# A change to a kernel

A Trainium2 kernel in Tile for eight cores. Each change is traced through the code before it is run; then its result is given, and at the end why.

## The inputs

From the reference program:

~~~python
D_MODEL = 1024
BATCH = 1
SEQ = 2048
DEPTH = 1
ATTN_HEADS = 16
ATTN_KV_HEADS = 4
HEAD_DIM = 64
ATTN_WIDTH = ATTN_HEADS * HEAD_DIM
KV_WIDTH = ATTN_KV_HEADS * HEAD_DIM
WINDOW = 128
BLOCK = 128
REL_BUCKETS = 32
REL_MAX_DIST = 128
SSM_EXPAND = 2
SSM_WIDTH = SSM_EXPAND * D_MODEL
SSM_HEAD_DIM = 64
SSM_HEADS = SSM_WIDTH // SSM_HEAD_DIM
SSM_GROUPS = 4
SSM_HEADS_PER_GROUP = SSM_HEADS // SSM_GROUPS
SSM_STATE = 128
CONV_WIDTH = 4
CHUNK = 128
XBC_WIDTH = SSM_WIDTH + 2 * SSM_GROUPS * SSM_STATE
DT_MIN = 0.001
DT_MAX = 0.1
N_BRANCH = 2
IN_WIDTH = ATTN_WIDTH + 2 * KV_WIDTH + ATTN_WIDTH + SSM_WIDTH + XBC_WIDTH + SSM_HEADS + N_BRANCH * D_MODEL
EPS = 1e-6
kernel_name = "hybrid_swa_sink_ssd_gated_merge"
_drawn_inputs = setup_float32
def setup_float32(seed: int = 0) -> dict:
    key = jax.random.key(0)
    ks = jax.random.split(key, 20)
    nrm = jax.random.normal
    L, D = DEPTH, D_MODEL
    dt0 = jnp.exp(jax.random.uniform(ks[12], (L, SSM_HEADS)) * (math.log(DT_MAX) - math.log(DT_MIN)) + math.log(DT_MIN))
    return {
        "x": nrm(ks[0], (BATCH, SEQ, D), jnp.float32),
        "c": nrm(ks[1], (BATCH, D), jnp.float32),
        "w_ada": nrm(ks[2], (L, D, 3 * D)) * (0.5 * D ** -0.5),
        "b_ada": 0.01 * nrm(ks[3], (L, 3 * D)),
        "norm_w": 1 + 0.02 * nrm(ks[4], (L, D)),
        "w_in": nrm(ks[5], (L, D, IN_WIDTH)) * D ** -0.5,
        "q_norm_w": 1 + 0.02 * nrm(ks[6], (L, HEAD_DIM)),
        "k_norm_w": 1 + 0.02 * nrm(ks[7], (L, HEAD_DIM)),
        "rel_bias": 0.5 * nrm(ks[8], (REL_BUCKETS, ATTN_HEADS)),
        "sinks": 0.5 * nrm(ks[9], (L, ATTN_HEADS)),
        "conv_w": nrm(ks[10], (L, CONV_WIDTH, XBC_WIDTH)) * CONV_WIDTH ** -0.5,
        "conv_b": 0.01 * nrm(ks[11], (L, XBC_WIDTH)),
        "dt_bias": dt0 + jnp.log(-jnp.expm1(-dt0)),
        "a_log": jnp.log(jax.random.uniform(ks[13], (L, SSM_HEADS), minval=1.0, maxval=16.0)),
        "d_skip": 1 + 0.1 * nrm(ks[14], (L, SSM_HEADS)),
        "ssm_norm_w": 1 + 0.02 * nrm(ks[15], (L, SSM_WIDTH)),
        "w_attn_proj": nrm(ks[16], (L, ATTN_WIDTH, D)) * ATTN_WIDTH ** -0.5,
        "w_ssm_proj": nrm(ks[17], (L, SSM_WIDTH, D)) * SSM_WIDTH ** -0.5,
        "w_out": nrm(ks[18], (L, D, D)) * D ** -0.5,
    }
def setup_float32(seed=0):
    import zlib
    import numpy as np
    out = dict(_drawn_inputs(seed))
    spreads = {}
    factors = {'b_ada': 8.0,
     'norm_w': 8.0,
     'q_norm_w': 8.0,
     'k_norm_w': 8.0,
     'rel_bias': 7.942,
     'sinks': 200.0,
     'conv_b': 64.0,
     'd_skip': 200.0,
     'ssm_norm_w': 200.0}
    for name, (base, spread) in spreads.items():
        noise = np.random.default_rng([zlib.crc32(name.encode()), seed]).standard_normal(out[name].shape)
        drawn = base * np.exp(spread * noise) if base else spread * noise
        out[name] = __import__('jax').numpy.asarray(drawn.astype(out[name].dtype))
    for name, factor in factors.items():
        out[name] = (out[name] * factor).astype(out[name].dtype)
    return out
def setup_inputs():
    return {k: jnp.asarray(v).astype(jnp.bfloat16) for k, v in setup_float32(0).items()}
~~~

## The kernel

This version passes the check below.

~~~python
import math
import numpy as np
import ml_dtypes
from concourse import mybir
import concourse.bass as bass
from concourse.masks import make_identity
from concourse.kernels.custom_comms.mesh import tile_mesh_allgather_device, tile_mesh_alltoall_device
F32 = mybir.dt.float32
BF = mybir.dt.bfloat16
AF = mybir.ActivationFunctionType
ALU = mybir.AluOpType
AX = mybir.AxisListType
EPS = 1e-6
GROUPS = [list(range(8))]
NEG = -1e30
C_Q, C_K, C_ZA, C_ZM, C_XBC, C_DT, C_G = 0, 1024, 1536, 2560, 4608, 7680, 7712
def input_shard_spec():
    ax = ("core_a", "core_b", "hbm")
    return {"w_ada": (None, None, ax), "b_ada": (None, ax)}
def _bucket(n):
    if n < 16:
        return n
    v = 16 + int(math.log(n / 16) / math.log(8.0) * 16)
    return min(v, 31)
from concourse.libnrt import PhysicalAddress, get_dma_mask_from_physical, logical_to_physical_core_id
def _ninc(arm):
    base = arm.logical - arm.logical % 8
    ph = [logical_to_physical_core_id(base + r, arm.node_id_4, trn_type="TRN2") for r in range(8)]
    return sum(bin(get_dma_mask_from_physical(p_, ph[0])).count("1") for p_ in ph)
def kernel(tc, ins, outs):
    nc = tc.nc
    V, S, T, G = nc.vector, nc.scalar, nc.tensor, nc.gpsimd
    ins = {k_: (v_[:, :, :] if len(v_.shape) == 3 else v_[:, :] if len(v_.shape) == 2 else v_[:]) for k_, v_ in ins.items()}
    x = ins["x"]
    w_in = ins["w_in"].rearrange("l (k p) n -> p (l k) n", p=128)
    w_at = ins["w_attn_proj"].rearrange("l (k p) n -> p (l k) n", p=128)
    w_ss = ins["w_ssm_proj"].rearrange("l (k p) n -> p (l k) n", p=128)
    w_ou = ins["w_out"].rearrange("l (k p) n -> p (l k) n", p=128)
    w_ada = ins["w_ada"].rearrange("l (k p) n -> p (l k) n", p=128)
    oh = np.zeros((128, 384), np.float32)
    for u in range(383):
        d = 255 - u
        if 0 <= d < 128:
            oh[_bucket(d), u] = 1.0
        else:
            oh[32, u] = NEG
    tri = np.triu(np.ones((128, 128), np.float32))
    bi = np.minimum(np.arange(128), np.where(np.arange(128) < 110, 128, 110 + (np.arange(128) - 110) // 2))
    cL = np.zeros((128, 128), np.float32)
    cR = np.zeros((128, 512), np.float32)
    cL[0:2] = 1.0
    for r in range(8):
        cR[2 + r, (r // 2) * 128:(r // 2 + 1) * 128] = 1.0
    for r in range(118):
        cL[10 + r] = -NEG * (bi > r)
        cR[10 + r] = np.tile(bi == r, 4)
    blk = np.kron(np.eye(2), np.ones((64, 64))) / 64.0
    eye = np.eye(128)
    cpk_np = np.concatenate([eye, eye[::-1], blk, tri, cL, oh, cR], axis=1)
    cpk_d = nc.inline_tensor(np.ascontiguousarray(cpk_np).astype(ml_dtypes.bfloat16), name="cpk_c")
    flag = np.ones((8, 128), np.float32)
    flag[0] = 0.0
    flag_d = nc.inline_tensor(flag, name="flag_c")
    bias_d = nc.dram_tensor("bias_scr", [16, 384], BF)
    ab_d = nc.dram_tensor("ab_scr", [2, 64, 256], BF)
    wait_d = nc.dram_tensor("wait_scr", [128, 3], F32)
    from contextlib import ExitStack
    with ExitStack() as es:
        es.enter_context(tc.manual_schedule(engines={nc.tensor.engine, nc.scalar.engine, nc.vector.engine, nc.sync.engine}))
        P = es.enter_context(tc.sbuf_pool(name="pers", bufs=1))
        R = es.enter_context(tc.sbuf_pool(name="ring", bufs=8))
        PS = es.enter_context(tc.psum_pool(name="ps", bufs=1))
        es1 = ExitStack()
        E1 = es1.enter_context(tc.sbuf_pool(name="ph1", bufs=1))
        def ps(tag, bufs, shape=(128, 512), dt=F32):
            return PS.tile(list(shape), dt, name=tag, tag=tag, bufs=bufs)
        def gps():
            return ps("g", 3)
        def tps():
            return ps("t", 2, (128, 1024), BF)
        S.preload_act_table_set("natural_log_exp_and_others")
        rowsC = P.tile([8, 128], BF, name="rowsC")
        nc.sync.dma_start(out=rowsC[:], in_=ins["c"].rearrange("b (k p) -> (b k) p", p=128))
        cpk = P.tile([128, 1536], BF, name="cpk")
        nc.scalar.dma_start(out=cpk[:, 0:128], in_=cpk_d[:, 0:128])
        wada = R.tile([128, 8, 384], BF, name="wada", tag="wch")
        nc.sync.dma_start(out=wada[:], in_=w_ada)
        pid = nc.sync.partition_id()
        xt = P.tile([128, 2, 1024], BF, name="xt")
        for t in range(2):
            nc.sync.dma_start(out=xt[:, t, :], in_=x[0, bass.ds(pid * 256 + t * 128, 128), :])
        xnh = R.tile([128, 4, 1024], BF, name="xnh", tag="wch")
        xh = xnh[:, 3, :]
        nc.sync.dma_start(out=xh, in_=x[0, bass.ds((pid * 256 + 1920) % 2048, 128), :])
        fl = P.tile([128, 1], F32, name="fl")
        nc.sync.dma_start(out=fl[:], in_=flag_d[bass.ds(pid, 1), :].rearrange("a p -> p a"))
        nc.sync.dma_start(out=cpk[:, 128:1536], in_=cpk_d[:, 128:1536])
        rowsB = P.tile([35, 128], BF, name="rowsB")
        nc.scalar.dma_start(out=rowsB[0:3, :], in_=ins["b_ada"].rearrange("b (k p) -> (b k) p", p=128))
        nc.scalar.dma_start(out=rowsB[3:11, :], in_=ins["norm_w"].rearrange("b (k p) -> (b k) p", p=128))
        nc.scalar.dma_start(out=rowsB[11:35, :], in_=ins["conv_b"].rearrange("b (k p) -> (b k) p", p=128))
        relb = E1.tile([33, 16], BF, name="relb")
        V.memset(relb[:], 1.0)
        G.dma_start(out=relb[0:32, :], in_=ins["rel_bias"])
        rowsA = E1.tile([98, 128], BF, name="rowsA")
        G.dma_start(out=rowsA[0:96, :], in_=ins["conv_w"].rearrange("l t (c p) -> (l t c) p", p=128))
        for r_, nm_ in ((96, "q_norm_w"), (97, "k_norm_w")):
            G.dma_start(out=rowsA[r_:r_ + 1, :].rearrange("p (a d) -> p a d", a=2), in_=ins[nm_].unsqueeze(1).to_broadcast([1, 2, 64]))
        def bcast_row(pool, name, ap, n):
            t = pool.tile([128, n], BF, name=name)
            G.dma_start(out=t[:], in_=(ap if len(ap.shape) == 2 else ap.unsqueeze(0)).to_broadcast([128, n]))
            return t
        dtb = bcast_row(P, "dtb", ins["dt_bias"], 32)
        alog = bcast_row(P, "alog", ins["a_log"], 32)
        snk = bcast_row(P, "snk", ins["sinks"], 16)
        dsk = bcast_row(P, "dsk", ins["d_skip"], 32)
        ident, flip, blk1, triB, cLt = (cpk[:, i * 128:(i + 1) * 128] for i in range(5))
        oht = cpk[0:33, 640:1024]
        cRt = cpk[:, 1024:1536]
        onesr = P.tile([1, 128], BF, name="onesr")
        V.memset(onesr[:], 1.0)
        ones32 = P.tile([128, 128], F32, name="ones32")
        V.memset(ones32[:], 1.0)
        epst = P.tile([128, 1], F32, name="epst")
        V.memset(epst[:], EPS)
        LT = P.tile([128, 16, 128], BF, name="LT", tag="LT", bufs=1)
        vx = E1.tile([128, 3, 4, 65], BF, name="vx")
        V.memset(vx[:], 1.0)
        def wcols(c):
            return w_in[:, :, c:c + 512]
        WL = [("kv", wcols(C_K)), ("q0", wcols(C_Q)), ("q1", wcols(C_Q + 512)), ("rr0", None), ("rr1", None)]
        zc = {"z%d" % c: wcols(C_ZM + c * 512 if c < 4 else C_ZA + (c - 4) * 512 if c < 6 else C_G + (c - 6) * 512) for c in range(10)}
        for nm_ in ("x4", "z6", "x5", "z7", "x0", "z8", "x1", "x2", "z9", "x3", "z4", "z5", "z0", "z1", "z2", "z3"):
            WL.append((nm_, zc[nm_] if nm_[0] == "z" else wcols(C_XBC + int(nm_[1]) * 512)))
        WL += [("a%d" % n, w_at[:, :, n * 512:(n + 1) * 512]) for n in range(2)]
        WL += [("s%d%d" % (kh, n), w_ss[:, kh * 8:(kh + 1) * 8, n * 512:(n + 1) * 512]) for n in range(2) for kh in range(2)]
        WL += [("o%d" % n, w_ou[:, :, n * 512:(n + 1) * 512]) for n in range(2)]
        W = {}
        wpos = [0]
        def ld(n=1):
            for _ in range(n):
                if wpos[0] >= len(WL):
                    return
                nm_, src_ = WL[wpos[0]]
                wpos[0] += 1
                if src_ is None:
                    W[nm_] = R.tile([128, 8, 512], BF, name="rr", tag="wch")
                    G.tensor_copy(W[nm_][:], cRt.unsqueeze(1).to_broadcast([128, 8, 512]))
                else:
                    W[nm_] = R.tile([128, 8, 512], BF, name="wch", tag="wch")
                    nc.sync.dma_start(out=W[nm_][:], in_=src_)
        pC = ps("s", 2, (128, 1024), BF)
        T.transpose(pC[:, 0:8], rowsC[:], ident[0:8, 0:8])
        cT = P.tile([128, 8], F32, name="cT")
        V.tensor_copy(cT[:], pC[:, 0:8])
        ce = P.tile([128, 8], F32, name="ce")
        S.activation(ce[:], cT[:], AF.Exp, scale=-1.0)
        V.tensor_scalar(ce[:], ce[:], 1.0, None, op0=ALU.add)
        V.reciprocal(ce[:], ce[:])
        cs = P.tile([128, 8], BF, name="cs")
        V.tensor_tensor(cs[:], ce[:], cT[:], op=ALU.mult)
        pB = ps("s", 2, (128, 1024), BF)
        T.transpose(pB[:, 0:35], rowsB[:], ident[0:35, 0:35])
        colB = P.tile([128, 35], F32, name="colB")
        V.tensor_copy(colB[:, 0:11], pB[:, 0:11])
        V.tensor_scalar(colB[:, 11:35], pB[:, 11:35], 0.5, None, op0=ALU.mult)
        mps = ps("v", 1)
        for j in range(3):
            for k in range(8):
                T.matmul(mps[:, j:j + 1], wada[:, k, j * 128:(j + 1) * 128], cs[:, k:k + 1], start=(k == 0), stop=(k == 7))
        mymod = P.tile([128, 3], F32, name="mymod")
        V.tensor_tensor(mymod[:], mps[:, 0:3], colB[:, 0:3], op=ALU.add)
        modT = P.tile([128, 8, 3], F32, name="modT")
        tile_mesh_allgather_device(tc, modT[:], mymod[:], "R p f -> S p R f", replica_groups=GROUPS)
        modc = modT[:].rearrange("p r f -> p (r f)")
        hT = P.tile([128, 8, 384], BF, name="hT")
        xall = [xt[:, 0, :], xt[:, 1, :], xh]
        ssx = P.tile([128, 3], F32, name="ssx")
        rsx = P.tile([128, 3], F32, name="rsx")
        S.activation(hT[:, 0:4, 0:256], xall[0].rearrange("p (a b) -> p a b", a=4), AF.Square, accum_out=ssx[:, 0:1])
        V.scalar_tensor_tensor(hT[:, 4:8, 0:256], xall[1].rearrange("p (a b) -> p a b", a=4), 1.0, xall[1].rearrange("p (a b) -> p a b", a=4), op0=ALU.mult, op1=ALU.mult, accum_out=ssx[:, 1:2])
        tpx = [tps(), tps(), ps("g", 3, (128, 1024), BF), ps("g", 3, (128, 1024), BF)]
        def xnorm(t):
            S.activation(rsx[:, t:t + 1], ssx[:, t:t + 1], AF.Ln, scale=1.0 / 1024, bias=epst[:])
            S.activation(rsx[:, t:t + 1], rsx[:, t:t + 1], AF.Exp, scale=-0.5)
            V.tensor_scalar(xnh[:, t, :], xall[t], rsx[:, t:t + 1], None, op0=ALU.mult)
        def xtr(t):
            for k in range(8):
                T.transpose(tpx[k // 4][:, (k % 4) * 256 + t * 128:(k % 4) * 256 + t * 128 + 128], xnh[:, t, k * 128:(k + 1) * 128], ident)
        xnorm(0)
        xtr(0)
        xnorm(1)
        S.activation(hT[:, 0:4, 0:256], xall[2].rearrange("p (a b) -> p a b", a=4), AF.Square, accum_out=ssx[:, 2:3])
        xtr(1)
        xnorm(2)
        for k in range(8):
            T.transpose(tpx[2 + k // 4][:, (k % 4) * 128:(k % 4 + 1) * 128], xnh[:, 2, k * 128:(k + 1) * 128], ident)
        wdt = P.tile([128, 8, 32], BF, name="wdt")
        nc.sync.dma_start(out=wdt[:], in_=w_in[:, :, C_DT:C_DT + 32])
        nc.sync.dma_start(out=wait_d[:, :], in_=mymod[:])
        ld(2)
        G.tensor_copy(LT[:], cLt.unsqueeze(1).to_broadcast([128, 16, 128]))
        g1 = P.tile([128, 8], F32, name="g1")
        V.scalar_tensor_tensor(g1[:], modc[:, 8:16], 1.0, colB[:, 3:11], op0=ALU.add, op1=ALU.mult)
        for kk in range(4):
            V.tensor_scalar(hT[:, kk, 128:384], tpx[0][:, kk * 256:kk * 256 + 256], g1[:, kk:kk + 1], modc[:, kk:kk + 1], op0=ALU.mult, op1=ALU.add)
            k = 4 + kk
            S.activation(hT[:, k, 128:384], tpx[1][:, kk * 256:kk * 256 + 256], AF.Identity, scale=g1[:, k:k + 1], bias=modc[:, k:k + 1])
        g1f = P.tile([128, 8], F32, name="g1f")
        V.tensor_scalar(g1f[:], g1[:], fl[:], None, op0=ALU.mult)
        sh1f = P.tile([128, 8], F32, name="sh1f")
        V.tensor_scalar(sh1f[:], modc[:, 0:8], fl[:], None, op0=ALU.mult)
        for kk in range(4):
            V.tensor_scalar(hT[:, kk, 0:128], tpx[2][:, kk * 128:(kk + 1) * 128], g1f[:, kk:kk + 1], sh1f[:, kk:kk + 1], op0=ALU.mult, op1=ALU.add)
            k = 4 + kk
            S.activation(hT[:, k, 0:128], tpx[3][:, kk * 128:(kk + 1) * 128], AF.Identity, scale=g1f[:, k:k + 1], bias=sh1f[:, k:k + 1])
        dps = ps("v", 1)
        for t in range(2):
            for k in range(8):
                T.matmul(dps[:, t * 32:t * 32 + 32], hT[:, k, 128 + t * 128:256 + t * 128], wdt[:, k, :], start=(k == 0), stop=(k == 7))
        bp = ps("s", 2)
        T.matmul(bp[0:16, 0:384], relb[:], oht, start=True, stop=True)
        bsm = E1.tile([16, 384], BF, name="bsm")
        V.tensor_copy(bsm[:], bp[0:16, 0:384])
        nc.scalar.dma_start(out=bias_d[:, :], in_=bsm[:])
        pA = ps("s", 2, (128, 1024), BF)
        T.transpose(pA[:, 0:98], rowsA[:], ident[0:98, 0:98])
        cw = P.tile([128, 98], F32, name="cw")
        V.tensor_scalar(cw[:, 0:96], pA[:, 0:96], 0.5, None, op0=ALU.mult)
        V.tensor_copy(cw[:, 96:98], pA[:, 96:98])
        wq8 = P.tile([128, 1], F32, name="wq8")
        V.tensor_scalar(wq8[:], cw[:, 96:97], 0.125, None, op0=ALU.mult)
        wk1 = cw[:, 97:98]
        fneg = P.tile([128, 1], F32, name="fneg")
        V.tensor_scalar(fneg[:], fl[:], 1.0, -NEG, op0=ALU.subtract, op1=ALU.mult)
        biasb = P.tile([128, 16, 256], BF, name="biasb", tag="bx", bufs=1)
        nc.sync.dma_start(out=biasb[:], in_=bass.AP(bias_d[:, :].tensor, 0, [[1, 128], [384, 16], [1, 256]]))
        ld(3)
        def sm(name, dt=F32, n=2):
            return P.tile([128, n, 32], dt, name=name)
        zdt, nzd, dt_, dtA, lnd = sm("zdt"), sm("nzd"), sm("dt_"), sm("dtA"), sm("lnd")
        Ac, tot, Ab, eA = sm("Ac"), sm("tot"), sm("Ab"), sm("eA", BF)
        w2, w2b = sm("w2", F32, 3), sm("w2b", BF, 3)
        dec0 = P.tile([128, 32], BF, name="dec0")
        tsum = P.tile([128, 32], F32, name="tsum")
        dect = P.tile([128, 32], F32, name="dect")
        eA1d = P.tile([128, 32], BF, name="eA1d")
        mine = P.tile([128, 8, 264], BF, name="mine")
        ea = P.tile([128, 32], F32, name="ea")
        ABs = E1.tile([64, 4, 128], BF, name="ABs")
        fl2 = lambda a: a[:].rearrange("p t h -> p (t h)")
        def dt1():
            V.tensor_tensor(zdt[:], dps[:, 0:64].rearrange("p (t h) -> p t h", t=2), dtb[:].unsqueeze(1).to_broadcast([128, 2, 32]), op=ALU.add)
            V.tensor_scalar(nzd[:], zdt[:], -1.0, None, op0=ALU.mult)
            V.tensor_tensor(nzd[:], nzd[:], zdt[:], op=ALU.min)
            S.activation(ea[:], alog[:], AF.Exp)
            S.activation(nzd[:], nzd[:], AF.Exp)
            S.activation(nzd[:], nzd[:], AF.Ln, bias=1.0)
            V.scalar_tensor_tensor(dt_[:], zdt[:], 0.0, nzd[:], op0=ALU.max, op1=ALU.add)
            V.tensor_tensor(dtA[:], dt_[:], ea[:].unsqueeze(1).to_broadcast([128, 2, 32]), op=ALU.mult)
            V.tensor_scalar(dtA[:], dtA[:], 60.0, None, op0=ALU.min)
            V.tensor_scalar(lnd[:], dt_[:], 1e-19, None, op0=ALU.max)
            S.activation(lnd[:], lnd[:], AF.Ln)
        def dt2():
            cps = ps("v", 1)
            T.matmul(cps[:, 0:64], triT[:], fl2(dtA), start=True, stop=True)
            T.matmul(cps[:, 64:128], ones32[:], fl2(dtA), start=True, stop=True)
            T.matmul(cps[0:64, 128:256], fl2(dtA), triT[:], start=True, stop=True)
            T.matmul(cps[0:64, 256:384], fl2(dtA), triT[:], start=True, stop=False)
            T.matmul(cps[0:64, 256:384], fl2(lnd), identf[:], start=False, stop=True)
            V.tensor_copy(ABs[:, 0, :], cps[0:64, 128:256])
            V.tensor_tensor(ABs[:, 1, :], cps[0:64, 128:256], ABs[:, 0, :], op=ALU.subtract)
            V.tensor_scalar(ABs[:, 2, :], cps[0:64, 256:384], -1.0, None, op0=ALU.mult)
            V.scalar_tensor_tensor(ABs[:, 3, :], cps[0:64, 256:384], -1.0, ABs[:, 2, :], op0=ALU.mult, op1=ALU.subtract)
            nc.scalar.dma_start(out=ab_d[:, :, :].rearrange("a h l -> h a l"), in_=ABs[:].rearrange("h (a s) l -> h a (s l)", a=2))
            V.tensor_copy(fl2(Ac), cps[:, 0:64])
            V.tensor_copy(fl2(tot), cps[:, 64:128])
        def dt3():
            V.tensor_tensor(Ab[:], Ac[:], lnd[:], op=ALU.add)
            V.tensor_tensor(w2[:, 0:2, :], Ab[:], tot[:], op=ALU.subtract)
            V.tensor_tensor(w2[:, 2, :], w2[:, 0, :], tot[:, 1, :], op=ALU.subtract)
            V.tensor_tensor(tsum[:], tot[:, 0, :], tot[:, 1, :], op=ALU.add)
            S.activation(eA[:], Ac[:], AF.Exp, scale=-1.0)
            S.activation(w2b[:], w2[:], AF.Exp)
            S.activation(dec0[:], tot[:, 0, :], AF.Exp, scale=-1.0)
            S.activation(dect[:], tsum[:], AF.Exp, scale=-1.0)
            abt = ab_d[:, :, :].tensor
            for t in range(2):
                nc.sync.dma_start(out=W["rr%d" % t][0:2], in_=bass.AP(abt, t * 32 * 256, [[128, 2], [256, 32], [1, 128]]))
            nc.sync.dma_start(out=LT[2:10], in_=bass.AP(abt, 64 * 256, [[128, 8], [1024, 16], [1, 128]]))
            ld(3)
            for j in range(8):
                V.tensor_copy(mine[:, j, 256:264].bitcast(F32), dect[:, j * 4:(j + 1) * 4])
            V.tensor_tensor(eA1d[:], eA[:, 1, :], dec0[:], op=ALU.mult)
        kT = E1.tile([128, 2, 384], BF, name="kT")
        qT = E1.tile([128, 8, 256], BF, name="qT")
        bias0 = E1.tile([128, 16, 128], BF, name="bias0")
        pend = []
        def norm1(pt_, n):
            sq = E1.tile([128, 512], BF, name="sq", bufs=2)
            S.activation(sq[:, 0:n], pt_[:, 0:n], AF.Square)
            return sq
        def norm2(pt_, n, wcol, dst, sq):
            mp = ps("v", 1)
            T.matmul(mp[:, 0:n], blk1, sq[:, 0:n], start=True, stop=True)
            rl = E1.tile([128, 512], F32, name="rl", bufs=1)
            S.activation(rl[:, 0:n], mp[:, 0:n], AF.Ln, bias=epst[:])
            S.activation(rl[:, 0:n], rl[:, 0:n], AF.Exp, scale=-0.5)
            V.scalar_tensor_tensor(dst, pt_[:, 0:n], wcol, rl[:, 0:n], op0=ALU.mult, op1=ALU.mult)
        def flush():
            while pend:
                norm2(*pend.pop(0))
        def vgroup(t):
            vp = gps()
            for k in range(8):
                T.matmul(vp[:, 0:256], hT[:, k, t * 128:(t + 1) * 128], W["kv"][:, k, 256:512], start=(k == 0), stop=(k == 7))
            V.tensor_copy(vx[:, t, :, 0:64], vp[:, 0:256].rearrange("p (h d) -> p h d", h=4))
        vgroup(1)
        dt1()
        triT = P.tile([128, 128], F32, name="triT")
        V.tensor_copy(triT[:], triB)
        identf = P.tile([128, 128], F32, name="identf")
        V.tensor_copy(identf[:], ident)
        vgroup(2)
        vgroup(0)
        for i in range(2):
            kp = gps()
            for k in range(8):
                T.matmul(kp[:, 0:384], W["kv"][:, k, i * 128:(i + 1) * 128], hT[:, k, :], start=(k == 0), stop=(k == 7))
            sq = norm1(kp, 384)
            if i == 0:
                dt2()
            flush()
            pend.append((kp, 384, wk1, kT[:, i, :], sq))
        dt3()
        ld()
        for i in range(2):
            wqv = W["q%d" % i][:].rearrange("p k (two c) -> p k two c", two=2)
            for jj in range(2):
                qp = gps() if (i, jj) == (1, 0) else ps("s", 2)
                for j2 in range(2):
                    j = jj * 2 + j2
                    for k in range(8):
                        for two in range(2):
                            T.matmul(qp[two * 64:two * 64 + 64, j2 * 256:(j2 + 1) * 256], wqv[:, k, two, j * 64:(j + 1) * 64], hT[:, k, 128:384], start=(k == 0), stop=(k == 7))
                sq = norm1(qp, 512)
                flush()
                if i == 0 and jj == 1:
                    V.tensor_scalar(bias0[:], biasb[:, :, 0:128], fneg[:], None, op0=ALU.add)
                pend.append((qp, 512, wq8[:], qT[:, i * 4 + jj * 2:i * 4 + jj * 2 + 2, :].rearrange("p a b -> p (a b)"), sq))
            ld()
        Ee = P.tile([128, 2, 32, 128], BF, name="Ee")
        epend = []
        def estep(t, hg):
            bcp = ps("t", 2)
            T.matmul(bcp[:], LT[:, t * 8 + hg, :], W["rr%d" % t][:, hg, :], start=True, stop=True)
            epend.append((t, hg, bcp))
            if hg == 7:
                ld()
        def eexp():
            while epend:
                t, hg, bcp = epend.pop(0)
                ev_ = Ee[:, t, hg * 4:hg * 4 + 4, :].rearrange("p a b -> p (a b)")
                S.activation(ev_, bcp[:], AF.Exp, scale=-1.0)
        ya = P.tile([128, 2, 16, 64], BF, name="ya")
        units = [(b, i, j2) for b in range(2) for i in range(2) for j2 in range(2)]
        ust = [dict() for _ in units]
        def at1(u):
            b, i, j2 = units[u]
            st = ust[u]
            sp = [ps("s", 2), ps("s", 2)]
            hb = [8 * i + 2 * j2, 8 * i + 4 + 2 * j2]
            for lh in range(2):
                if b == 0:
                    spv = sp[lh][:].rearrange("p (a b) -> p a b", a=2)
                    T.matmul(spv[:, :, 0:128], flip, bias0[:, hb[lh]:hb[lh] + 2, :], start=True, stop=False)
                    T.matmul(spv[:, :, 128:256], flip, biasb[:, hb[lh]:hb[lh] + 2, 128:256], start=False, stop=False)
                else:
                    T.matmul(sp[lh][:], flip, biasb[:, hb[lh]:hb[lh] + 2, :].rearrange("p a b -> p (a b)"), start=True, stop=False)
            for e in range(2):
                for lh in range(2):
                    T.matmul(sp[lh][:, e * 256:(e + 1) * 256], qT[lh * 64:lh * 64 + 64, i * 4 + 2 * j2 + e, b * 128:(b + 1) * 128],
                             kT[lh * 64:lh * 64 + 64, i, b * 128:b * 128 + 256], start=False, stop=(e == 1))
            mx = E1.tile([128, 2, 2], F32, name="mx", bufs=3)
            for lh in range(2):
                V.reduce_max(mx[:, lh, :], sp[lh][:].rearrange("p (a b) -> p a b", a=2), axis=AX.X)
            snkv = snk[:].rearrange("p (i lh j e) -> p i lh j e", i=2, lh=2, j=2)[:, i, :, j2, :]
            V.tensor_tensor(mx[:], mx[:], snkv, op=ALU.max)
            nm = E1.tile([128, 2, 2], F32, name="nm", bufs=3)
            V.tensor_scalar(nm[:], mx[:], -1.0, None, op0=ALU.mult)
            es_ = E1.tile([128, 2, 2], F32, name="es_", bufs=4)
            V.tensor_tensor(es_[:], nm[:], snkv, op=ALU.add)
            st.update(es_=es_, hb=hb, sp=sp, nm=nm)
        def at1x(u):
            st = ust[u]
            sp, nm, es_ = st["sp"], st["nm"], st["es_"]
            pr = E1.tile([128, 4, 256], BF, name="pr", bufs=2)
            for lh in range(2):
                for e in range(2):
                    S.activation(pr[:, lh * 2 + e, :], sp[lh][:, e * 256:(e + 1) * 256], AF.Exp, bias=nm[:, lh, e:e + 1])
            S.activation(es_[:], es_[:], AF.Exp)
            st["pr"] = pr
        def at2(u):
            st = ust[u]
            ptp = tps()
            for hh in range(4):
                for c in range(2):
                    T.transpose(ptp[:, (hh * 2 + c) * 128:(hh * 2 + c + 1) * 128], st["pr"][:, hh, c * 128:(c + 1) * 128], ident)
            pt = E1.tile([128, 8, 128], BF, name="pt", bufs=2)
            V.tensor_copy(pt[:].rearrange("p a b -> p (a b)"), ptp[:])
            st["pt"] = pt
        def at3(u):
            b, i, j2 = units[u]
            st = ust[u]
            pv = ps("v", 1)
            for hh in range(4):
                kvh = 2 * i + hh // 2
                for c in range(2):
                    T.matmul(pv[:, hh * 65:(hh + 1) * 65], st["pt"][:, hh * 2 + c, :], vx[:, b + c, kvh, :], start=(c == 0), stop=(c == 1))
            pvv = pv[:, 0:260].rearrange("p (a b) -> p a b", a=4)
            dn = E1.tile([128, 4], F32, name="dn", bufs=3)
            V.tensor_tensor(dn[:].unsqueeze(2), pvv[:, :, 64:65], st["es_"][:].rearrange("p a b -> p (a b)").unsqueeze(2), op=ALU.add)
            V.reciprocal(dn[:], dn[:])
            for lh in range(2):
                V.tensor_tensor(ya[:, b, st["hb"][lh]:st["hb"][lh] + 2, :], pvv[:, lh * 2:lh * 2 + 2, 0:64], dn[:, lh * 2:lh * 2 + 2].unsqueeze(2).to_broadcast([128, 2, 64]), op=ALU.mult)
        cv = E1.tile([128, 24, 256], BF, name="cv")
        pcv = []
        def cvfin():
            while pcv:
                xp, ct, tab = pcv.pop(0)
                V.scalar_tensor_tensor(tab[:], xp[:, 2:258], cw[:, 48 + ct:49 + ct], tab[:], op0=ALU.mult, op1=ALU.add)
                V.scalar_tensor_tensor(cv[:, ct, :], xp[:, 3:259], cw[:, 72 + ct:73 + ct], tab[:], op0=ALU.mult, op1=ALU.add)
        def zgroup(c, t, mid=None, hold=False):
            zp = gps()
            for k in range(8):
                T.matmul(zp[:], hT[:, k, 128 + t * 128:256 + t * 128], W["z%d" % c][:, k, :], start=(k == 0), stop=(k == 7))
            if t == 1:
                ld()
            if mid:
                mid()
            if c < 6 and hold:
                zpend.append((c, t, zp))
                return
            zev(c, t, zp)
        zpend = []
        def zev(c, t, zp):
            if c < 6:
                S.activation(zg[:, t, c * 512:(c + 1) * 512], zp[:], AF.Silu)
            else:
                S.activation(zg[:, t, c * 512:(c + 1) * 512], zp[:], AF.Tanh, scale=0.5)
        def xgroup(ct, mid, dv=False):
            c6, j = ct // 4, ct % 4
            xp = gps()
            for k in range(8):
                T.matmul(xp[:, 0:259], W["x%d" % c6][:, k, j * 128:(j + 1) * 128], hT[:, k, 125:384], start=(k == 0), stop=(k == 7))
            flush()
            mid()
            ta = E1.tile([128, 256], F32, name="ta", bufs=3)
            tb = E1.tile([128, 256], F32, name="tb", bufs=2)
            S.activation(ta[:], xp[:, 0:256], AF.Identity, scale=cw[:, ct:ct + 1], bias=colB[:, 11 + ct:12 + ct])
            if dv:
                cvfin()
                V.scalar_tensor_tensor(ta[:], xp[:, 1:257], cw[:, 24 + ct:25 + ct], ta[:], op0=ALU.mult, op1=ALU.add)
            else:
                S.activation(tb[:], xp[:, 1:257], AF.Copy, scale=cw[:, 24 + ct:25 + ct])
                G.tensor_tensor(ta[:], ta[:], tb[:], op=ALU.add)
                cvfin()
            pcv.append((xp, ct, ta))
            if j == 3:
                ld()
        zg = P.tile([128, 2, 5120], BF, name="zg")
        bcT = P.tile([128, 8, 256], BF, name="bcT")
        xsb = P.tile([128, 2, 2560], BF, name="xsb")
        cbs = P.tile([128, 8, 128], BF, name="cbs")
        gate = P.tile([128, 1024], BF, name="gate")
        pth = []
        def ctanh(c6, h):
            th = E1.tile([128, 512], F32, name="th", bufs=2)
            S.activation(th[:], cv[:, c6 * 4 + h * 2:c6 * 4 + h * 2 + 2, :].rearrange("p a b -> p (a b)"), AF.Tanh)
            pth.append((c6, h, th))
        def csil():
            while pth:
                c6, h, th = pth.pop(0)
                src = cv[:, c6 * 4 + h * 2:c6 * 4 + h * 2 + 2, :].rearrange("p a b -> p (a b)")
                dst = bcT[:, (c6 - 4) * 4 + h * 2:(c6 - 4) * 4 + h * 2 + 2, :].rearrange("p a b -> p (a b)") if c6 >= 4 else src
                V.scalar_tensor_tensor(dst, th[:], 1.0, src, op0=ALU.add, op1=ALU.mult)
        def gates(half):
                gp = ps("v", 1)
                for kk in range(4):
                    k = half * 4 + kk
                    T.matmul(gp[:, kk * 128:(kk + 1) * 128], modc[:, 16 + k:17 + k].to_broadcast([128, 128]), identf[:], start=True, stop=True)
                S.activation(gate[:, half * 512:(half + 1) * 512], gp[:], AF.Copy, scale=0.5)
        def cbm(t):
            cbp = ps("s", 2)
            for g in range(4):
                T.matmul(cbp[:, g * 128:(g + 1) * 128], bcT[:, g, t * 128:(t + 1) * 128], bcT[:, 4 + g, t * 128:(t + 1) * 128], start=True, stop=True)
            V.tensor_tensor(cbs[:, t * 4:(t + 1) * 4, :], cbp[:].rearrange("p (a b) -> p a b", a=4), triB.unsqueeze(1).to_broadcast([128, 4, 128]), op=ALU.mult)
        def mmul(t, g):
            ev_ = Ee[:, t, g * 8:(g + 1) * 8, :]
            V.tensor_tensor(ev_, ev_, cbs[:, t * 4 + g, :].unsqueeze(1).to_broadcast([128, 8, 128]), op=ALU.mult)
        def tokmaj(c5):
            src = bcT[:, 0:4, :] if c5 == 4 else cv[:, c5 * 4:c5 * 4 + 4, :]
            tp = tps()
            for t in range(2):
                for j in range(4):
                    T.transpose(tp[:, t * 512 + j * 128:t * 512 + (j + 1) * 128], src[:, j, t * 128:(t + 1) * 128], ident)
            dst, src_ = xsb[:, :, c5 * 512:(c5 + 1) * 512], tp[:].rearrange("p (t c) -> p t c", t=2)
            if c5 in (1, 2):
                S.activation(dst, src_, AF.Copy)
            else:
                V.tensor_copy(dst, src_)
        def xwts(g):
            xw = []
            for v in range(3):
                t = 1 if v == 1 else 0
                w = E1.tile([128, 8, 64], BF, name="xw%d" % v, tag=("sq", "sq", "rl")[v], bufs=(2, 2, 1)[v])
                (G if v == 0 else V).tensor_tensor(w[:], xsb[:, t, g * 512:(g + 1) * 512].rearrange("p (h d) -> p h d", h=8),
                                                   w2b[:, v, g * 8:(g + 1) * 8].unsqueeze(2).to_broadcast([128, 8, 64]), op=ALU.mult)
                xw.append(w[:].rearrange("p a b -> p (a b)"))
            return xw
        def states(g, xw):
            if g == 0:
                s0l.append(P.tile([128, 2048], BF, name="s0", tag="LT", bufs=1))
            sp1 = ps("s", 2)
            T.matmul(sp1[:], xsb[:, 1, 2048 + g * 128:2048 + (g + 1) * 128], xw[1], start=True, stop=False)
            T.matmul(sp1[:], xsb[:, 0, 2048 + g * 128:2048 + (g + 1) * 128], xw[2], start=False, stop=True)
            S.activation(mine[:, 2 * g:2 * g + 2, 0:256], sp1[:].rearrange("p (a b) -> p a b", a=2), AF.Copy)
            sp0 = ps("s", 2)
            T.matmul(sp0[:], xsb[:, 0, 2048 + g * 128:2048 + (g + 1) * 128], xw[0], start=True, stop=True)
            S.activation(s0l[0][:, g * 512:(g + 1) * 512], sp0[:], AF.Copy)
        xq = [c6 * 4 + j for c6 in (4, 5, 0, 1, 2, 3) for j in range(4)]
        gq = [(c, t) for c in range(6, 10) for t in range(2)]
        eq = [(t, hg) for t in range(2) for hg in range(8)]
        zq = [(4, 0), (4, 1), (5, 0), (5, 1)]
        tq = {}
        for k_, c6 in enumerate((4, 5, 0, 1, 2, 3)):
            a_, b_ = ((8, 9), (12, 13), (16, 17), (24, 25), (28, 29), (32, 33))[k_]
            tq[a_], tq[b_] = (c6, 0), (c6, 1)
        xw = {}
        s0l = []
        def tok(c5):
            tokmaj(c5)
            if c5 < 4:
                xw[c5] = xwts(c5)
        post = {i_: [] for i_ in range(40)}
        post[2].append(lambda: gates(0))
        post[3].append(lambda: gates(1))
        post[18].append(lambda: tok(4))
        post[20] += [lambda: cbm(0), lambda: cbm(1)]
        for g_, (a_, b_) in enumerate(((22, 28), (26, 29), (30, 33))):
            post[a_].append(lambda g_=g_: tok(g_))
            post[b_].append(lambda g_=g_: states(g_, xw[g_]))
        for g_, a_ in enumerate((24, 28, 32, 34)):
            post[a_].append(lambda g_=g_: mmul(0, g_))
        post[35].append(lambda: tok(3))
        ASTART = 2
        for i in range(32 + 4):
            u, ph = divmod(i - ASTART, 4)
            def mid():
                if i == 1:
                    S.preload_act_table_set("exp_and_others")
                if i % 4 == 3 and i < 32:
                    cvfin()
                eexp()
                if ph == 1 and 0 <= u < 8:
                    at1x(u)
                if i in tq:
                    ctanh(*tq[i])
                if i == 33:
                    S.preload_act_table_set("silu_and_others")
            if i < 32:
                if i % 4 == 3:
                    zgroup(*gq.pop(0), mid)
                else:
                    xgroup(xq.pop(0), mid, dv=i % 4 == 2 and i < 22)
            else:
                zgroup(*zq.pop(0), mid, hold=True)
                if i == 32:
                    cvfin()
            csil()
            if i >= 33:
                while zpend:
                    zev(*zpend.pop(0))
            for _ in range((1, 0, 2, 0)[ph]):
                if eq and i >= 4:
                    estep(*eq.pop(0))
            if ph == 0 and 0 <= u < 8:
                at1(u)
            elif ph == 1 and 0 <= u - 1 < 8:
                at3(u - 1)
            elif ph == 3 and 0 <= u < 8:
                at2(u)
            for f_ in post[i]:
                f_()
        eexp()
        xda = P.tile([128, 2, 32, 64], BF, name="xda", tag="bx", bufs=1)
        for t in range(2):
            for g in range(4):
                G.tensor_tensor(xda[:, t, g * 8:(g + 1) * 8, :], xsb[:, t, g * 512:(g + 1) * 512].rearrange("p (h d) -> p h d", h=8), dsk[:, g * 8:(g + 1) * 8].unsqueeze(2).to_broadcast([128, 8, 64]), op=ALU.mult)
        def rstd(t):
            S.activation(rg[:, t, :], ssg[:, t, :], AF.Ln, scale=1.0 / 512, bias=epst[:])
            S.activation(rg[:, t, :], rg[:, t, :], AF.Exp, scale=-0.5)
        def ynorm(t, g):
            yg = zg[:, t, g * 512:(g + 1) * 512]
            V.scalar_tensor_tensor(yg, yg, rg[:, t, g:g + 1], nw_row[:, g * 512:(g + 1) * 512], op0=ALU.mult, op1=ALU.mult)
        def aproj(t, n):
            pp = gps()
            for k in range(8):
                T.matmul(pp[:], yaT[t][:, k, :], W["a%d" % n][:, k, :], start=(k == 0), stop=(k == 7))
            m = zg[:, t, 3072 + n * 512:3584 + n * 512]
            V.scalar_tensor_tensor(m, m, 1.0, pp[:], op0=ALU.add, op1=ALU.mult)
        yT = [None, None]
        def ytr(t):
            yT[t] = E2.tile([128, 16, 128], BF, name="yT", bufs=2)
            for half in range(2):
                tp = tps()
                for j in range(8):
                    T.transpose(tp[:, j * 128:(j + 1) * 128], zg[:, t, (half * 8 + j) * 128:(half * 8 + j + 1) * 128], ident)
                S.activation(yT[t][:, half * 8:(half + 1) * 8, :].rearrange("p a b -> p (a b)"), tp[:], AF.Copy)
        def sproj(t, n):
            pp = gps()
            for k in range(16):
                T.matmul(pp[:], yT[t][:, k, :], W["s%d%d" % (k // 8, n)][:, k % 8, :], start=(k == 0), stop=(k == 15))
            m = zg[:, t, 3072 + n * 512:3584 + n * 512]
            m2 = zg[:, t, 4096 + n * 512:4608 + n * 512]
            V.scalar_tensor_tensor(m2, m2, 1.0, pp[:], op0=ALU.add, op1=ALU.mult)
            V.tensor_tensor(m, m, m2, op=ALU.add)
        mT = [None, None]
        def mtr(t, n):
            if n == 0:
                mT[t] = E2.tile([128, 8, 128], BF, name="mT", bufs=2)
            tp = tps()
            for j in range(4):
                T.transpose(tp[:, j * 128:(j + 1) * 128], zg[:, t, 3072 + n * 512 + j * 128:3072 + n * 512 + (j + 1) * 128], ident)
            S.activation(mT[t][:, n * 4:n * 4 + 4, :].rearrange("p a b -> p (a b)"), tp[:, 0:512], AF.Copy)
        ot = [None, None]
        opp = {}
        def oproj(t, n, halves=(0, 1)):
            if n == 0 and 0 in halves:
                ot[t] = E2.tile([128, 1024], BF, name="ot", bufs=2)
            if 0 in halves:
                opp[t, n] = gps()
            pp = opp[t, n]
            for k in (k_ for h_ in halves for k_ in range(h_ * 4, h_ * 4 + 4)):
                T.matmul(pp[:], mT[t][:, k, :], W["o%d" % n][:, k, :], start=(k == 0), stop=(k == 7))
            if 1 not in halves:
                return
            V.tensor_tensor(ot[t][:, n * 512:(n + 1) * 512], pp[:], xt[:, t, n * 512:(n + 1) * 512], op=ALU.add)
        evs = {}
        def prep():
            for t in range(2):
                evs[0, t] = Ee[:, t].rearrange("p (r a) c -> p r (a c)", r=8)
            evs[1, 0] = xsb[:].rearrange("p t c -> p (t c)")[:, 0:4096].rearrange("p (r c) -> p r c", r=8)
            evs[1, 1] = xda[:].rearrange("p t h d -> p (t h d)").rearrange("p (r c) -> p r c", r=8)
        def sendall():
            pieces = [(0, 0), (0, 1), (1, 0), (1, 1)]
            for arm in tc.SwitchCoreId([mybir.EngineType.Pool]):
                r = arm.logical % 8
                dst = logical_to_physical_core_id(arm.logical - r, arm.node_id_4, trn_type="TRN2")
                pa = PhysicalAddress.from_phys(dst)
                for t, n in pieces:
                    cc.remote_dma(evs[t, n][:, r, :], ot[t][:, n * 512:(n + 1) * 512], remote_sem=cc.sems[t * 2 + n], pid=pa.pnc, routing_id=pa.rid,
                                  dma_engine_mask=get_dma_mask_from_physical(arm.pa.phys, dst))
                if r == 0:
                    for t, n in pieces:
                        cc.wait_inc(cc.sems[t * 2 + n], _ninc(arm), acquire=[evs[t, n]])
            for t, n in pieces:
                nc.sync.dma_start(out=outs[0].rearrange("b (r t p) d -> (b t) p r d", t=2, p=128)[t][:, :, n * 512:(n + 1) * 512], in_=evs[t, n])
        zgroup(0, 0)
        states(3, xw[3])
        es1.close()
        E2 = es.enter_context(tc.sbuf_pool(name="ph2", bufs=1))
        recv = E2.tile([128, 8, 264], BF, name="recv")
        tile_mesh_alltoall_device(tc, recv[:], mine[:], replica_groups=GROUPS)
        hout = E2.tile([128, 8, 256], BF, name="hout")
        V.memset(hout[:, 0, :], 0.0)
        htmp = E2.tile([128, 4, 64], F32, name="htmp")
        hin = E2.tile([128, 8, 256], BF, name="hin")
        hinv = hin[:].rearrange("p a b -> p (a b)")
        nw_row = bcast_row(E2, "nw_row", ins["ssm_norm_w"], 2048)
        ssg = E2.tile([128, 2, 4], F32, name="ssg")
        rg = E2.tile([128, 2, 4], F32, name="rg")
        def scan():
            for r in range(7):
                if r == 0:
                    V.tensor_copy(hout[:, 1, :], recv[:, 0, 0:256])
                else:
                    V.tensor_tensor(htmp[:], hout[:, r, :].rearrange("p (a b) -> p a b", a=4), recv[:, r, 256:264].bitcast(F32).unsqueeze(2).to_broadcast([128, 4, 64]), op=ALU.mult)
                    V.tensor_tensor(hout[:, r + 1, :], htmp[:].rearrange("p a b -> p (a b)"), recv[:, r, 0:256], op=ALU.add)
            tile_mesh_alltoall_device(tc, hin[:], hout[:], replica_groups=GROUPS)
        def hview(ap):
            return ap.rearrange("p (a b) -> p a b", a=8)
        def u1(g):
            yo = ps("s", 2)
            T.matmul(yo[:], bcT[:, 4 + g, 128:256], s0l[0][:, g * 512:(g + 1) * 512], start=True, stop=True)
            u = E2.tile([128, 8, 64], BF, name="u", bufs=4)
            V.tensor_tensor(u[:], hview(yo[:]), eA[:, 1, g * 8:(g + 1) * 8].unsqueeze(2).to_broadcast([128, 8, 64]), op=ALU.mult)
            G.tensor_tensor(xda[:, 1, g * 8:(g + 1) * 8, :], xda[:, 1, g * 8:(g + 1) * 8, :], u[:], op=ALU.add)
        def yd(t, g):
            yp = ps("t", 2)
            for h in range(8):
                T.matmul(yp[:, h * 64:(h + 1) * 64], Ee[:, t, g * 8 + h, :], xsb[:, t, g * 512 + h * 64:g * 512 + (h + 1) * 64], start=(h == 0), stop=(h == 7))
            ydt = E2.tile([128, 8, 64], BF, name="ydt", bufs=4)
            S.activation(ydt[:].rearrange("p a b -> p (a b)"), yp[:], AF.Copy)
            G.tensor_tensor(xda[:, t, g * 8:(g + 1) * 8, :], xda[:, t, g * 8:(g + 1) * 8, :], ydt[:], op=ALU.add)
        def yA(t, gs):
            tt = []
            for g in gs:
                yo = ps("s", 2)
                T.matmul(yo[:], bcT[:, 4 + g, t * 128:(t + 1) * 128], hinv[:, g * 512:(g + 1) * 512], start=True, stop=True)
                t1 = E2.tile([128, 8, 64], BF, name="t1", bufs=3)
                er = eA[:, 0, :] if t == 0 else eA1d[:]
                V.tensor_tensor(t1[:], hview(yo[:]), er[:, g * 8:(g + 1) * 8].unsqueeze(2).to_broadcast([128, 8, 64]), op=ALU.mult)
                tt.append(t1)
            for g, t1 in zip(gs, tt):
                V.tensor_tensor(t1[:], t1[:], xda[:, t, g * 8:(g + 1) * 8, :], op=ALU.add)
            for g, t1 in zip(gs, tt):
                yg = zg[:, t, g * 512:(g + 1) * 512]
                V.tensor_tensor(yg, t1[:].rearrange("p a b -> p (a b)"), yg, op=ALU.mult)
                jk = E2.tile([128, 512], BF, name="jk")
                S.activation(jk[:], yg, AF.Square, accum_out=ssg[:, t, g:g + 1])
        yaT = [None, None]
        def yat(t):
            yag = zg[:, t, 2048:3072]
            V.tensor_tensor(yag, ya[:, t].rearrange("p a b -> p (a b)"), yag, op=ALU.mult)
        def yat2(t):
            yag = zg[:, t, 2048:3072]
            yaT[t] = E2.tile([128, 8, 128], BF, name="yaT", bufs=2)
            tp = tps()
            for j in range(8):
                T.transpose(tp[:, j * 128:(j + 1) * 128], yag[:, j * 128:(j + 1) * 128], ident)
            S.activation(yaT[t][:].rearrange("p a b -> p (a b)"), tp[:], AF.Copy)
        zgroup(1, 0)
        yat(0)
        yat(1)
        yd(0, 0)
        yd(0, 1)
        mmul(1, 0)
        mmul(1, 1)
        zgroup(2, 0)
        scan()
        yd(0, 2)
        yd(0, 3)
        yat2(0)
        zgroup(3, 0)
        yat2(1)
        u1(0)
        u1(1)
        mmul(1, 2)
        mmul(1, 3)
        zgroup(0, 1)
        u1(2)
        u1(3)
        yd(1, 0)
        yd(1, 1)
        zgroup(1, 1)
        yd(1, 2)
        yd(1, 3)
        zgroup(2, 1)
        zgroup(3, 1)
        yA(0, (0, 1))
        S.preload_act_table_set("natural_log_exp_and_others")
        aproj(0, 0)
        yA(0, (2, 3))
        rstd(0)
        aproj(0, 1)
        for n in range(2):
            for k in range(8):
                G.tensor_tensor(W["o%d" % n][:, k, :], W["o%d" % n][:, k, :], gate[:, n * 512:(n + 1) * 512], op=ALU.mult)
        for g in range(4):
            ynorm(0, g)
        yA(1, (0, 1))
        aproj(1, 0)
        ytr(0)
        yA(1, (2, 3))
        rstd(1)
        aproj(1, 1)
        for g in range(4):
            ynorm(1, g)
        sproj(0, 0)
        ytr(1)
        sproj(0, 1)
        prep()
        cc = es.enter_context(tc.collective(replica_groups=GROUPS, shared_outs=list(evs.values()), sems=4))
        mtr(0, 0)
        sproj(1, 0)
        mtr(0, 1)
        oproj(0, 0)
        oproj(0, 1)
        mtr(1, 0)
        sproj(1, 1)
        oproj(1, 0, (0,))
        mtr(1, 1)
        oproj(1, 1, (0,))
        oproj(1, 0, (1,))
        oproj(1, 1, (1,))
        sendall()
~~~

## The check

Each version is built for the chip and then run in the instruction-level simulator with its race detector on. The run must end, and the outputs must be finite and agree with the reference within bounds. A version can fail by a data race, a semaphore race, a deadlock, NaN or inf, wrong values, a read of memory that it has not written, or a refusal by the build. The simulator fills memory that was never written with NaN and refuses most reads of bytes that still belong to an earlier tile. Tile gives a tile its slot at its first write; tiles of one tag take their slots in the order in which the code first writes them, while other ready work may be reordered; a deadlock over slots is found when the kernel is built.

## Change 1, to the kernel above

~~~diff
--- before.py
+++ after.py
@@ -534,7 +534,7 @@
         zq = [(4, 0), (4, 1), (5, 0), (5, 1)]
         tq = {}
         for k_, c6 in enumerate((4, 5, 0, 1, 2, 3)):
-            a_, b_ = ((8, 9), (12, 13), (16, 17), (24, 25), (28, 29), (32, 33))[k_]
+            a_, b_ = ((8, 9), (12, 13), (16, 17), (22, 23), (27, 28), (32, 33))[k_]
             tq[a_], tq[b_] = (c6, 0), (c6, 1)
         xw = {}
         s0l = []
@@ -545,11 +545,11 @@
         post = {i_: [] for i_ in range(40)}
         post[2].append(lambda: gates(0))
         post[3].append(lambda: gates(1))
-        post[18].append(lambda: tok(4))
+        post[17].append(lambda: tok(4))
         post[20] += [lambda: cbm(0), lambda: cbm(1)]
-        for g_, (a_, b_) in enumerate(((22, 28), (26, 29), (30, 33))):
+        for g_, (a_, b_) in enumerate(((21, 25), (25, 29), (29, 33))):
+            post[b_].insert(0, lambda g_=g_: states(g_, xw[g_]))
             post[a_].append(lambda g_=g_: tok(g_))
-            post[b_].append(lambda g_=g_: states(g_, xw[g_]))
         for g_, a_ in enumerate((24, 28, 32, 34)):
             post[a_].append(lambda g_=g_: mmul(0, g_))
         post[35].append(lambda: tok(3))
@@ -562,8 +562,6 @@
                 if i % 4 == 3 and i < 32:
                     cvfin()
                 eexp()
-                if ph == 1 and 0 <= u < 8:
-                    at1x(u)
                 if i in tq:
                     ctanh(*tq[i])
                 if i == 33:
@@ -581,15 +579,17 @@
             if i >= 33:
                 while zpend:
                     zev(*zpend.pop(0))
-            for _ in range((1, 0, 2, 0)[ph]):
+            for _ in range((0, 2, 1, 0)[ph]):
                 if eq and i >= 4:
                     estep(*eq.pop(0))
             if ph == 0 and 0 <= u < 8:
                 at1(u)
+            elif ph == 3 and 0 <= u < 8:
+                at2(u)
             elif ph == 1 and 0 <= u - 1 < 8:
                 at3(u - 1)
-            elif ph == 3 and 0 <= u < 8:
-                at2(u)
+            elif ph == 2 and 0 <= u < 8:
+                at1x(u)
             for f_ in post[i]:
                 f_()
         eexp()
~~~

### Trace

1. The diff, hunk by hunk.
- `tq` pairs: the tanh halves of c6=1 move from i=24,25 to 22,23, and those of c6=2 from 28,29 to 27,28 (`cv`, tag `th`).
- `post`: tok(4) moves 18→17. tok(0..2) move to 21, 25, 29. states(0..2) move to 25, 29, 33, inserted at index 0 (tags `s`, `t`, `sq`, `rl`, `LT`).
- `mid`: the `at1x` call at ph 1 is removed.
- estep counts per ph go from (1,0,2,0) to (0,2,1,0) (tag `t`, `LT`, `rr0/rr1`, `ld`).
- The branch chain is reordered, and `at1x(u)` is added at ph 2, after the esteps (tags `s`, `pr`).

2. Tanh timing. X groups skip i%4==3, so x1 (ct 4..7) runs at i=16,17,18,20 and x2 (ct 8..11) at 21,22,24,25. Is `cv` final before the earlier ctanh? ct 7 is appended to `pcv` at i=20, and `cvfin()` inside xgroup at i=21 finishes it. ctanh(1,0) at 22 reads ct 4,5 and ctanh(1,1) at 23 reads ct 6,7. ct 11 is appended at 25 and finished at 26; ctanh(2,0) and (2,1) follow at 27 and 28. Each `csil()` comes later in the same iteration, so in code order `th` (bufs=2) never holds more than one unread tile. Written before read in every case.

3. The tok reads. tok(4) at 17 reads `bcT[:, 0:4]`, written by csil at 8 and 9. tok(0) at 21 reads c6=0, siluted at 16,17. tok(1) at 25 follows 23; tok(2) at 29 follows 28. cbm at 20 needs `bcT` 4..7, done at 13. These hold.

4. Order within `post`. For g=0, post[25]=[states0] and post[21]=[tok0]. For g=1, states1 goes into post[29] and tok1 is appended to post[25], giving [states0, tok1]. For g=2, post[29]=[states1, tok2] and post[33]=[states2]. `xw[g_]` is looked up when the lambda runs: states(0) at 25 follows tok(0) at 21, so the key exists. Tags `sq` (bufs=2) and `rl` (bufs=1) hold the three tiles of `xwts(g)`; states(g) reads them before tok(g+1) writes the next three, in code order. tok(3) at 35 follows states(2) at 33. No slot is requested before its last reader is issued.

5. Does states(0), moved from 28 to 25, take `LT` too early? `s0` has tag `LT`, bufs=1, and `LT` is last read by the sixteenth estep. Steps start at i>=4: i=4 (ph 2) one; 7,8 give three, total 4; 11,12 total 7; 15,16 total 10; 19,20 total 13; 23,24 total 16. The last LT read is at i=24, one iteration before the first write of `s0` at 25. Both take 4096 bytes per partition. The margin is one iteration but the order is right, and Tile's release of LT waits for that matmul.

6. PSUM tag `t`, two slots. At ph 1, mid's `eexp()` drains first, then two esteps take both slots. Is another `t` tile asked for before they drain? at3 uses `v`, and tok falls on 17,21,25,29, all ph 3; tok(3) at 35 is ph 1, but `eq` is empty after 24. At ph 2 `eexp()` on ScalarE reads both before the one further estep. At ph 3 `eexp()` drains that one before at2 and tok, whose tiles are copied out at once. At ph 0 none is taken. No cycle.

7. PSUM tag `s`, two slots. at1 at ph 0 takes both, now until at1x at ph 2. Does anything ask for `s` between? Posts at ph 0 and 1 with `s`: cbm at 20 is ph 2 and runs after at1x(4), because `for f_ in post[i]` follows the branch. states at 25, 29, 33 are ph 3 and finish with ScalarE copies before at1 at 26 and 30. gates uses `v`. The longer hold meets no rival.

8. The attention chain. at1(u) ph 0, at1x(u) ph 2, at2(u) ph 3, at3(u) at ph 1 of the next u. For u=0: i=2, 4, 5, 7. For u=7: i=30, 32, 33, 35, and `range(36)` reaches 35. `pr` is written before at2's transposes. `nm` (3), `es_` (4), `pr` (2) and `pt` (2) hold at most two live tiles. `es_` receives its Exp at ph 2, before at3 adds it.

9. Activation tables. at1x(7) moves to i=32, close to `S.preload_act_table_set("silu_and_others")` in mid of i=33. The Trainium skill's ScalarE page states that a function missing from the active set gives garbage without a fault. The Exp at i=32 is issued before i=33's mid on the same manually ordered queue. ctanh(3,1) at 33 precedes the preload in mid. eexp is empty from i=26 on. The sets match.

10. The weight ring. Does the later estep(0,7) starve a load? It was the eighth step at i=12 and is now the eighth at i=15, with its `ld()`. The loads run, up to i=25: i=4 x1, 7 x2, 9 z9, 14 x3, 15 z4 (z7 ended), 15 z5 (rr0 ended), 20 z0, 23 z1, 24 z2 (rr1 ended), 25 z3. Every `ld()` in the loop follows the last read of one ring tile, so one slot comes free for each load. x3 is needed at 26 and z4 at 32; both are loaded well before. x2 is needed at 21, before rr1 ends at 24, but the slots of x4 and z6 came free at 4 and 7, and rr1 also ended at 24 under the old counts (2,3,5,6,8,9,11,12,14,15,16). Nothing turns into a cycle here.

11. `Ee` and `mmul`. Steps 1..8 (t=0) are issued by i=15 and drained at i=16; mmul(0,0) runs at 24 with `cbs` from 20. mmul(1,·) comes after the loop, while the last step drains in mid of i=25. Values and order are kept.

12. Weighing. No new operand, shape or engine appears, and no wait is removed by hand. The riskiest new access is the `s0` write in states(0) at 25 into LT's only slot, closed by the sixteenth estep at i=24; next is at1x(7)'s Exp at 32, closed by the preload standing at 33. The forecast is a pass.

Verdict before the run: it passes the check (chance of passing: 90 in 100).

### Result

The version passed the check.

## Why change 1 passed

A near version deadlocked:

~~~text
concourse.bass_interp.DeadlockException: Deadlock detected!
Tile xda_1754 (needed by I-1755, InstTensorTensor from kernel.py::599) is waiting for a slot of tag 'bx' of pool 'pers' (bufs=1); all of that tag's slots are held by biasb_307.
Tile xw0_1436 (needed by I-1437, InstTensorTensor from kernel.py::517) is waiting for a slot of tag 'sq' of pool 'ph1' (bufs=2); all of that tag's slots are held by xw0_1293, xw1_1295.
[cut]
~~~

From that version to this one:

~~~diff
--- before.py
+++ after.py
@@ -548,7 +548,7 @@
         post[17].append(lambda: tok(4))
         post[20] += [lambda: cbm(0), lambda: cbm(1)]
-        for g_, (a_, b_) in enumerate(((21, 28), (25, 29), (29, 33))):
+        for g_, (a_, b_) in enumerate(((21, 25), (25, 29), (29, 33))):
+            post[b_].insert(0, lambda g_=g_: states(g_, xw[g_]))
             post[a_].append(lambda g_=g_: tok(g_))
-            post[b_].append(lambda g_=g_: states(g_, xw[g_]))
         for g_, a_ in enumerate((24, 28, 32, 34)):
             post[a_].append(lambda g_=g_: mmul(0, g_))
~~~

The place that could break is tag `sq` (`bufs=2`): each `xwts(g)` takes both slots, and only `states(g, xw[g])` reads them. Here `post[25]` is [states(0), tok(1)] and `post[29]` is [states(1), tok(2)]. The readers precede the next writers in code order, and states(0) finds the `s` slots free since at1x(5) at i=24.

The near version put states(0) at 28 behind tok(1) at 25. Its message shows `xw0_1436` waiting for `sq`, held by `xw0_1293, xw1_1295`, which fit tok(0)'s tiles.

Likely cycle (the message is cut and does not list it all): tok(1)'s vector multiply waits for states(0). states(0) needs `s` slots held by at1(6) from i=26, which at1x(6) frees at 28. at1x(6) needs `nm`, which the stalled VectorE writes later. The `bx` line is probably downstream: `biasb` is still needed by at1.

The original kernel also ran tok(1), at 26, before states(0), at 28. There at1(6) preceded tok(1) at i=26, and at1x(6) ran at 27 without the stalled vector work. The rule, a slot is free only after its last reader, comes from the code order and the message.

On a chip. No chip run of this version is shown, and a pass in the simulator leaves that open.

The trace in hindsight. The forecast was right. Step 4 decided it: it lists `post[25]=[states0, tok1]` and closes tag `sq` by code order, which is exactly what the near version lacked. Step 7 supplies the other half, that at1 now holds both `s` slots from ph 0 to ph 2 and states at 25, 29 and 33 fall on ph 3. Neither step joins the two into the cycle. Step 12 ranks the `s0` write in LT's slot as riskiest; the near run points to `sq` instead. The recounted esteps (1, 4, 7, 10, 13, 16 by i=24), ring loads and phases agree with the code. The pass settles the doubts on `LT`, `t` and the ring for the checker. No step rests on left-out lines.

To carry over. When a change moves a tile's producer or its reader between steps, check that each tag's last reader is issued before the next writer of a full tag, or that this reader needs nothing queued behind the stalled writer, PSUM slots included.
